# A change to a kernel

A Trainium2 kernel in raw Bass. Each change is traced through the code before it is run; then its result is given, and at the end why.

## The inputs

From the reference program:

~~~python
D_MODEL = 1024
BATCH = 1
SEQ = 512
DEPTH = 1
DEC_BATCH = 8
DEC_SEQ = 4
PAST_LEN = 1024
PAGE_SIZE = 128
D_MIX = D_MODEL
D_A = D_MIX // 4
G_A = 4
GD_A = D_A // G_A
CHUNK = 128
HEAD_DIM = 64
H_B = (D_MIX - D_A) // HEAD_DIM
D_B = H_B * HEAD_DIM
D_IN = 2 * D_A + 3 * D_B
DILATED = ((128, 1), (512, 4), (2048, 16))
WIN_MAX = max(w for w, _ in DILATED)
QBLK = 128
ROT_DIM = HEAD_DIM // 4
ROPE_THETA = 500000.0
PEER_HEADS = 8
N_KEYS = 128
N_EXPERTS = N_KEYS * N_KEYS
D_KEY = 256
DK_HALF = D_KEY // 2
TOPK = 16
TOK_BLK = 256
EPS = 1e-6
NEG = -1e30
kernel_name = "hybrid_gmlp_dilated_peer_step"
_drawn_inputs = setup_inputs
def setup_inputs(seed: int = 0) -> dict:
    key = jax.random.key(seed)
    ks = jax.random.split(key, 20)
    buf = min(WIN_MAX, PAST_LEN)
    f32 = jnp.float32
    nrm = lambda k, shape, sc: jax.random.normal(k, shape, f32) * sc
    return {
        "x_prompt": nrm(ks[0], (BATCH, SEQ, D_MODEL), 1.0),
        "x_sample": nrm(ks[1], (DEC_BATCH, DEC_SEQ, D_MODEL), 1.0),
        "cache_k_win": nrm(ks[2], (DEPTH, DEC_BATCH, buf, H_B, HEAD_DIM), 1.0),
        "cache_v_win": nrm(ks[3], (DEPTH, DEC_BATCH, buf, H_B, HEAD_DIM), 1.0),
        "attn_norm": 1.0 + nrm(ks[4], (DEPTH, D_MODEL), 0.02),
        "w_in": nrm(ks[5], (DEPTH, D_MODEL, D_IN), D_MODEL ** -0.5),
        "ln_v_g": 1.0 + nrm(ks[6], (DEPTH, D_A), 0.02),
        "ln_v_b": nrm(ks[7], (DEPTH, D_A), 0.02),
        "w_s": nrm(ks[8], (DEPTH, G_A, CHUNK, CHUNK), CHUNK ** -0.5),
        "b_s": 1.0 + nrm(ks[9], (DEPTH, G_A, CHUNK), 0.1),
        "w_out": nrm(ks[10], (DEPTH, D_MIX, D_MODEL), D_MIX ** -0.5),
        "ffn_norm": 1.0 + nrm(ks[11], (DEPTH, D_MODEL), 0.02),
        "peer_w_q": nrm(ks[12], (DEPTH, D_MODEL, PEER_HEADS * D_KEY), D_MODEL ** -0.5),
        "peer_sub_keys": nrm(ks[13], (DEPTH, PEER_HEADS, 2, N_KEYS, DK_HALF), DK_HALF ** -0.5),
        "peer_u": nrm(ks[14], (DEPTH, N_EXPERTS, D_MODEL), D_MODEL ** -0.5),
        "peer_v": nrm(ks[15], (DEPTH, N_EXPERTS, D_MODEL), 0.25),
        "final_norm": 1.0 + nrm(ks[16], (D_MODEL,), 0.02),
    }
def setup_inputs(seed=0):
    import zlib
    import numpy as np
    out = dict(_drawn_inputs(seed))
    spreads = {}
    factors = {'attn_norm': 2.829,
     'ln_v_g': 19.484,
     'ln_v_b': 20.205,
     'ffn_norm': 9.695,
     'final_norm': 23.367}
    for name, (base, spread) in spreads.items():
        noise = np.random.default_rng([zlib.crc32(name.encode()), seed]).standard_normal(out[name].shape)
        drawn = base * np.exp(spread * noise) if base else spread * noise
        out[name] = __import__('jax').numpy.asarray(drawn.astype(out[name].dtype))
    for name, factor in factors.items():
        out[name] = (out[name] * factor).astype(out[name].dtype)
    return out
~~~

## The kernel

This version passes the check below. Parts that the changes do not touch are left out, as marked.

~~~python
import math
from contextlib import ExitStack
import numpy as np
import concourse.bass as bass
from concourse import mybir
from concourse.alu_op_type import AluOpType as ALU
ACT = mybir.ActivationFunctionType
AX = mybir.AxisListType
F32 = mybir.dt.float32
U32 = mybir.dt.uint32
P = 128
D = 1024
KD = D // P
# ... lines 14 to 38 left out
GROWS = SROWS // NCG
HEADS = 8
NKEYS = 128
TOPK = 16
SLOTS = HEADS * TOPK
UR, VR, XR = 6, 12, 6
DG = 4
RING = 3
GROUPS = P // NSAMP
LINKS = 12
STEPS = [HEADS] * (NT - 1) + [HEADS // GROUPS]
FIRST = [sum(STEPS[:t]) for t in range(NT)]
NSTEP = sum(STEPS)
# ... lines 52 to 59 stand in the diff
          y_p, y_s, k_p, v_p, k_s, v_s, gv_s):
    ctx = ExitStack()
    with ctx:
        def sb(name, n, dt=F32):
            return ctx.enter_context(nc.sbuf_tensor(name, [P, n], dt))
        def sem(name):
            return ctx.enter_context(nc.semaphore(name))
        area_w = sb("area_w", 16384)
        area_r = sb("area_r", 14720)
        area_t = sb("area_t", KD * TOK)
        area_x = sb("area_x", NT * D)
        area_v = sb("area_v", 6400)
        area_c = sb("area_c", 3328)
        def cut(area, a, *dims):
            n = math.prod(dims)
            v = area[:, a:a + n]
            if len(dims) == 2:
                v = v.rearrange("p (a b) -> p a b", a=dims[0])
            if len(dims) == 3:
                v = v.rearrange("p (a b c) -> p a b c", a=dims[0], b=dims[1])
            return v
        PIECE = KD * 512
        w_o_half = [cut(area_w, (1 + i) * PIECE, KD // 2, D) for i in range(2)]
        WQ = KD * 2 * P
        wq_first = [cut(area_w, h * WQ, KD, 2 * P) for h in range(2 * RING)] + [cut(area_v, DB, KD, 2 * P), cut(area_x, 5 * HALF, KD, 2 * P)]
        kc = [cut(area_w, (1 + s) * PIECE, PAIRS, CK) for s in range(2)]
        VC_SPLIT = 3
        vc_even = cut(area_w, 0, CK // P, DB)
        vc_odd = [cut(area_v, NT * DB, VC_SPLIT, DB), cut(area_c, 1408, CK // P - VC_SPLIT, DB)]
        w_o_cols = [cut(area_w, (1 - c) * PIECE, KD, 512) for c in range(2)]
        wq_ring = [cut(area_w, 2 * PIECE + a, KD, 2 * P) for a in (0, WQ, 2 * WQ + D)]
        s_rest = cut(area_w, 0, NT - 1, HEADS, 2 * NKEYS)
        x_first = cut(area_w, RING * PIECE, D)
        s_first = cut(area_w, RING * PIECE + D, HEADS, 2 * NKEYS)
        cand = cut(area_w, RING * PIECE + 3 * D, TOPK * TOPK)
        cand_left = cut(area_w, RING * PIECE + 3 * D + 256, TOPK * TOPK)
        hot = cut(area_w, RING * PIECE + 3 * D + 512, 2 * TOPK * TOPK).rearrange("p (c i j) -> p c i j", c=2, i=TOPK)
# ... lines 97 to 103 stand in the diff
        h_stage = u_ring
        xn_first = u_ring[UR - 1]
        featT = cut(area_t, 0, KD, TOK)
        x_tile = [x_first] + [cut(area_x, t * D, D) for t in range(1, NT)]
        SR = 4
        k_stage = [cut(area_x, (s if s < 2 else s + 3) * HALF, HALF) for s in range(2 * NT)]
        q_stage = [cut(area_x, s * HALF, HALF) for s in (2, 3, 4, 12, 9, 10, 11, 8)]
        rope_a, rope_b = [cut(area_v, NT * DB - 2 * 3 * 96 + s * 3 * 96, 3 * 96) for s in range(2)]
        q_stage_first = [cut(area_r, 2 * PAIRS * TOK + (UR - 1) * D + s * HALF, HALF) for s in range(2)]
        q_col_first = [cut(area_x, 2 * HALF + c * P, P) for c in range(2)]
        REST = TOK - P
        q_col_rest = [cut(area_x, c * REST, REST) for c in range(2)]
        score = [cut(area_x, s * SCOLS, SCOLS) for s in range(SR)]
        probT = [cut(area_x, SR * SCOLS + s * 512, 512) for s in range(2)]
        score_first = [cut(area_r, 2 * PAIRS * TOK + s * P, P) for s in range(SR)]
        probT_first = [cut(area_r, 2 * PAIRS * TOK + (SR + s) * P, P) for s in range(4)]
        probT_pair = [cut(area_r, 2 * PAIRS * TOK + (SR + 2 * s) * P, 2 * P) for s in range(2)]
# ... lines 121 to 127 left out
        xn_tile = [xn_first] + [cut(area_v, (t - 1) * D, D) for t in range(1, NT)]
        y_junk = cut(area_v, NT * D, D)
# ... lines 130 to 142 left out
        wd = [cut(area_c, g * D, D) for g in range(3)] + [cut(area_v, (NT - 1) * D, D)]
        diag = [cut(area_c, s * P, P) for s in range(DG)]
        eye_samp = cut(area_c, D, NSAMP)
        w_col = cut(area_c, D + P, SLOTS)
        bent = cut(area_c, D + 2 * P, SLOTS)
        den = cut(area_v, (NT + 1) * D, NSTEP)
        eid_samp = cut(area_c, 3072, SLOTS)
        gate_samp = cut(area_c, 3200, SLOTS)
        gain = sb("gain", D)
# ... lines 152 to 158 left out
        tops_all = sb("tops", SLOTS)
# ... lines 160 to 162 left out
        eid = sb("eid", 2 * SLOTS, U32)
        eidx = sb("eidx", SLOTS)
        eidT = sb("eidT", 2 * SLOTS, U32)
        gate = sb("gate", SLOTS)
        gate_grp = sb("gate_grp", NSAMP)
        hid_two = sb("hid", 2 * SLOTS)
        hid = [hid_two[:, s * SLOTS:(s + 1) * SLOTS] for s in range(2)]
# ... lines 170 to 175 left out
        both = rtu[:, 0:2 * TOPK], rt[:, 2 * TOPK:4 * TOPK]
# ... lines 177 to 181 left out
        bank = [ctx.enter_context(nc.psum_tensor(f"bank{i}", [P, 2, 512], F32)) for i in range(4)]
        def half(i):
            return bank[i // 2][:, i % 2, :]
# ... lines 185 to 187 left out
        x_cur = wide(1, D)
# ... lines 189 to 208 left out
        p_turned, pT_ready, pv_done, att_ready = sem("p_turned"), sem("pT_ready"), sem("pv_done"), sem("att_ready")
# ... lines 210 to 216 left out
        u_landed = [sem(f"u_landed{s}") for s in range(UR)]
        v_landed = [sem(f"v_landed{s}") for s in range(VR)]
        x_landed = [sem(f"x_landed{s}") for s in range(XR)]
# ... lines 220 to 224 left out
        u_free, v_free = sem("u_free"), sem("v_free")
# ... lines 226 to 228 left out
        eid_ready, eidx_ready, eid_samp_ready = sem("eid_ready"), sem("eidx_ready"), sem("eid_samp_ready")
        eid_turned, eidT_ready = sem("eid_turned"), sem("eidT_ready")
# ... lines 231 to 251 left out
        def out_half(u):
            return half(u % 3) if u < NC else half((u - NC) % 2)
# ... lines 254 to 259 left out
        ATT, GROUP = [], []
        for pr in range(PAIRS):
            GROUP.append([len(ATT), len(ATT) + 1])
            ATT += [(2 * pr, 0), (2 * pr + 1, 0)]
        NG0, NU0 = len(GROUP), len(ATT)
        n_pairs = PAIRS * (NT - 2)
        for i in range(n_pairs):
            pr, t = i // (NT - 2), 1 + i % (NT - 2)
            GROUP.append([len(ATT), len(ATT) + 1])
            ATT += [(2 * pr, t), (2 * pr + 1, t)]
            if i % 2 == 1 and i // 2 < NB:
                GROUP.append([len(ATT)])
                ATT.append(("s", i // 2))
        NG = len(GROUP)
        samp_at = {b: ATT.index(("s", b)) for b in range(NB)}
        samp_group = {b: GROUP.index([samp_at[b]]) for b in range(NB)}
        NORMED = [sum(ATT[i][0] != "s" for i in range(u + 1)) for u in range(len(ATT))]
        def grouped(t):
            return t == SAMP
        def span(u):
            return (P, (u[1] + 1) * P) if u[0] != "s" else (NCG * CG, SCOLS)
        def score_of(u):
            return score_first[u % SR] if u < NU0 else score[u % SR]
        def prob_of(u):
            return probT_first[u % 4] if u < NU0 else probT[u % 2]
        def score_psum(u, n):
            return half(u % 2)[:, 0:n] if ATT[u][0] != "s" else wide(0, n)
        U_OF = [SLOTS] * (NT - 1) + [SLOTS // GROUPS]
        U_END = [sum(U_OF[:t + 1]) for t in range(NT)]
# ... lines 289 to 295 stand in the diff
        def tile_of(i):
            return next(t for t in range(NT) if i < U_END[t])
        N_ITER = NG - NG0 + 3
        ROOM = [1 if t == SAMP else {"uv": 10, "q": 6, "k": 6, "v": 8}[CHUNKS[c][0]] for c, t in UNITS[NC:]]
        def dots_by_unit(u):
            return DOTS_FIRST + (DOTS_PROJ - DOTS_FIRST) * sum(ROOM[:u - NC + 1]) // sum(ROOM)
        def dots_in_group(i, j):
            if not NG0 <= i < NG:
                return 0
            sample = ATT[GROUP[i][0]][0] == "s"
            before = i + 1 < NG and ATT[GROUP[i + 1][0]][0] == "s"
            if j == 0:
                return 2 if sample else 1
# ... lines 309 to 336 left out
        def _(sp):
# ... lines 338 to 364 left out
            for m in range(RING, NC):
                sp.wait_ge(proj_done, units_through(m - RING))
                load_w(m)
                if m == RING:
                    sp.dma_start(gain[:], gains[0:1, :].broadcast_to([P, D])).then_inc(gain_in, 16)
# ... lines 370 to 380 left out
            sp.dma_start(gain[:], gains[1:2, :].broadcast_to([P, D])).then_inc(gain_in, 16)
# ... lines 382 to 423 left out
            for b in range(NB):
# ... lines 425 to 429 left out
                else:
                    sp.wait_ge(route_link, HEADS * LINKS)
# ... lines 432 to 438 left out
            sp.wait_ge(pv_done, len(ATT))
# ... lines 440 to 447 left out
            sp.dma_start(gain[:], gains[2:3, :].broadcast_to([P, D])).then_inc(gain_in, 16)
# ... lines 449 to 458 left out
        def _(pe):
            pe.wait_ge(ident_in, 16)
            def turn(out, src, n):
                return pe.transpose(out, src, ident[0:n, 0:n])
            def keep_clock(n):
                for _ in range(n):
                    pe.matmul(half(7)[:, 0:P], ident[:], ident[:], start=True, stop=True)
            def turn_h(t):
# ... lines 467 to 475 left out
                for k in range(KD):
                    mm = turn(bank[b][:, k // 4, (k % 4) * P:(k % 4) * P + n], src[0:n, k * P:(k + 1) * P], n)
                mm.then_inc(h_turned, 1)
            def turn_qk(i):
# ... lines 480 to 485 left out
                for j in range(3):
                    mm = turn(half(4 + i % 2)[:, j * P:j * P + n], src[0:n, j * P:(j + 1) * P], n)
                mm.then_inc(qk_turned, 1)
            def mix(t):
# ... lines 490 to 494 left out
                for g in range(GA):
                    lhs = w_s[:, g * P:(g + 1) * P] if t < SAMP else w_sb[0:n, g * NSAMP:(g + 1) * NSAMP]
                    mm = pe.matmul(half(6 + t % 2)[0:n, g * HD:(g + 1) * HD], lhs, vn[0:n, t, g * HD:(g + 1) * HD],
# ... lines 498 to 528 left out
            def turn_gated(t):
# ... lines 530 to 533 left out
                for k in range(2):
                    mm = turn(half(6 + t % 2)[:, k * P:k * P + n], u_tok[0:n, t, k * P:(k + 1) * P], n)
                mm.then_inc(g_turned, 1)
            def scores(u):
                unit = ATT[u]
                sample = unit[0] == "s"
                if u >= 1 and (sample or ATT[u - 1][0] == "s"):
                    pe.wait_ge(masked, u)
                elif u >= 2:
                    pe.wait_ge(masked, u - 1)
                if not sample:
                    h, t = unit
                    r0, pr = HD * (h % 2), h // 2
                    n = (t + 1) * P
                    mm = pe.matmul(score_psum(u, n), qT[r0:r0 + HD, pr, t * P:(t + 1) * P], kT[r0:r0 + HD, pr, 0:n],
                                   start=True, stop=True)
                else:
                    b = unit[1]
                    pe.wait_ge(qb_ready, b + 1)
                    pe.wait_ge(kc_in[b % 2], 16 * (b // 2 + 1))
                    for lo, hi, src in ((0, 512, kc[b % 2][:, :, 0:512]), (512, CK, kc[b % 2][:, :, 512:CK]),
                                        (CK, SCOLS, kT[:, :, SEQ:TOK])):
                        for i in range(2):
                            for g in range(NCG):
                                pr = 2 * g + i
                                mm = pe.matmul(wide(0, D)[CG * g:CG * g + CG, lo:hi],
                                               q_blk[b % 2][:, pr * CG:(pr + 1) * CG],
                                               src[:, pr, :], start=(i == 0), stop=(i == 1))
                mm.then_inc(scored, 1)
            def turn_probs(u):
                r, n = span(ATT[u])
                if ATT[u][0] != "s":
                    pe.wait_ge(normed, NORMED[u])
                else:
# ... lines 568 to 570 left out
                for j, a in enumerate(range(0, n, P)):
                    w = min(P, n - a)
                    if ATT[u][0] != "s":
                        mm = turn(half(4 + u % 2)[0:w, j * r:(j + 1) * r], score_of(u)[0:r, a:a + w], r)
                    else:
                        rows = ident[0:r, 0:r].rearrange("p (g w) -> p g w", w=CG)[:, :, 0:GROWS]
                        out = half(4 + u % 2)[0:w, j * SROWS:(j + 1) * SROWS].rearrange("p (g w) -> p g w", w=GROWS)
                        mm = pe.matmul(out, score_of(u)[0:r, a:a + w], rows, start=True, stop=True)
                mm.then_inc(p_turned, 1)
            def outputs(us):
# ... lines 581 to 584 left out
                u, unit, out = us[0], ATT[us[0]], half(6 + us[0] % 2)
                if unit[0] != "s":
                    t = unit[1]
                    for j in range(t + 1):
                        for u in us:
                            h = ATT[u][0]
                            r0 = HD * (h % 2)
                            mm = pe.matmul(half(6 + u % 2)[r0:r0 + HD, 0:P], v_tok[:, j, h * HD:(h + 1) * HD],
# ... lines 593 to 613 left out
            def turn_outputs(u):
                pe.wait_ge(o_copied, ATT[u][1] + 1)
                for c in range(2):
                    mm = turn(half(6 + u % 2)[:, c * OROWS:(c + 1) * OROWS], o_stage[0:OROWS, c * P:(c + 1) * P], OROWS)
                mm.then_inc(o_turned, 1)
            def attend(lo, hi):
                def group(i):
                    return GROUP[i] if lo <= i < hi else []
                for i in range(lo, hi + 3):
                    for u in group(i):
                        scores(u)
                    for u in group(i - 3):
                        if ATT[u][0] == "s":
                            turn_outputs(u)
                    for u in group(i - 1):
# ... lines 629 to 634 stand in the diff
                    pe.wait_ge(pT_ready, 2 * (g - 1))
                for j, u in enumerate(GROUP[g]):
                    turn(half(4 + g % 2)[:, j * P:(j + 1) * P], score_of(u)[:, 0:P], P).then_inc(p_turned, 1)
            def output_pair(g):
                pe.wait_ge(pT_ready, 2 * g + 2)
                if g >= 2:
                    pe.wait_ge(att_ready, 2 * (g - 1))
                for j, u in enumerate(GROUP[g]):
                    h = ATT[u][0]
                    pe.matmul(half(6 + g % 2)[HD * j:HD * j + HD, 0:P], v_tok[:, 0, h * HD:(h + 1) * HD],
                              prob_of(u), start=True, stop=True).then_inc(pv_done, 1)
            def project_first(k):
                m = KD // 2
# ... lines 648 to 651 left out
                for c in range(2):
                    mm = pe.matmul(half(2 + c), featT[:, k, 0:P], w_o_half[k // m][:, k % m, c * 512:(c + 1) * 512],
# ... lines 654 to 656 left out
            def attend_first():
                for i in range(NG0 + 3):
                    if i < NG0:
                        for u in GROUP[i]:
                            scores(u)
                    if 1 <= i <= NG0:
                        turn_pair(i - 1)
                    if 2 <= i <= NG0 + 1:
# ... lines 665 to 667 left out
            def project_out(t, c, tokens=0):
# ... lines 669 to 672 left out
                ps = half(4 + c)
                def w(k, lo, hi):
                    return w_o_cols[c][:, k, lo - c * 512:hi - c * 512]
                for k in range(KD):
                    if k == KD // 2:
                        weigh_first(tokens)
# ... lines 679 to 690 left out
                weigh_first(tokens)
            made = [0]
            def weigh_first(n):
                for j in range(made[0], made[0] + n):
                    weigh(j)
                made[0] += n
            def turn_xn(t):
# ... lines 698 to 701 left out
                for i in range(2):
# ... lines 703 to 707 left out
                    for k in range(4):
                        f = (i * 4 + k) * P
                        mm = turn(half(6 + i)[:, k * P:k * P + n], src[0:n, f:f + P], n)
                    mm.then_inc(xn_turned, 1)
            def queries(i, tokens=0):
                for c in range(2):
                    half_queries(i, c, tokens)
            def half_queries(i, c, tokens=0):
                h = JOBS[i][0]
                a, n = job_tokens(i)
                w = wq_first[h] if i < HEADS else wq_ring[(i - HEADS) % 3]
                if i < HEADS:
                    pe.wait_ge(wq_in[h], 16)
                else:
                    pe.wait_ge(wq_again[(i - HEADS) % 3], 16 * ((i - HEADS) // 3 + 1))
                if i >= 1:
                    pe.wait_ge(q_copied[c], i)
                for k in range(KD):
                    mm = pe.matmul(half(4 + c)[:, 0:n], w[:, k, c * P:(c + 1) * P], featT[:, k, a:a + n],
                                   start=(k == 0), stop=(k == KD - 1))
                    if k == KD - 1:
# ... lines 729 to 735 stand in the diff
                    pe.wait_ge(q_copied[c], i + 1)
                for t in ts:
                    a, n = TILES[t]
                    k = score_at[t, h]
                    if k >= 2:
                        pe.wait_ge(s_ready, k - 1)
                    for c in range(2):
                        col = q_col_first[c] if i < HEADS else q_col_rest[c][:, a - first:a - first + n]
# ... lines 744 to 753 stand in the diff
            def start_sum(t):
                n = TILES[t][1]
                if t >= 2:
                    pe.wait_ge(acc_read, t)
                for c in range(2):
                    mm = pe.matmul(acc[0:n, c, :], ident[0:n, 0:n], x_tile[t][0:n, c * 512:(c + 1) * 512],
                                   start=(t != 1), stop=False, skip_group_check=True)
                return mm
            def weigh(j):
                s, c, g = j % VR, j // GROUPS, j % GROUPS
                pe.wait_ge(v_landed[s], 16 * (j // VR + 1))
                for e in range(2):
                    mm = pe.matmul(acc[CG * g:CG * g + CG, e, :], wd[g][:, c * CG:c * CG + CG],
                                   v_ring[s][:, e * 512:(e + 1) * 512], start=False, stop=False, skip_group_check=True)
                mm.then_inc(v_free, 1)
            def add_slot(t, j):
                i = X_END[t - 1] + j
                s, n = x_slot(i), TILES[t][1]
                pe.wait_ge(x_landed[s], 16 * (i // XR + 1))
                pe.wait_ge(diag_ready, by_pe(i) + 1)
                for c in range(2):
                    mm = pe.matmul(acc[0:n, c, :], diag[by_pe(i) % DG][:, 0:n], x_ring[s][:, D + c * 512:D + (c + 1) * 512],
# ... lines 776 to 797 left out
            key_scores(0)
            turn_h(2)
            for h in range(1, HEADS):
# ... lines 801 to 803 left out
                else:
                    key_scores(h - 1)
# ... lines 806 to 808 left out
            key_scores(HEADS - 1)
            pe.wait_ge(hT_ready, NT)
            pe.wait_ge(s_ready, HEADS)
            for u in range(NC, len(UNITS) + 2):
                if u < len(UNITS):
                    project(u)
                for i in TURN_AT.get(u, ()):
                    turn_qk(i)
                for t in range(1, NT):
                    if u == MIX_AT[t]:
                        mix(t)
            for t in range(1, NT):
                turn_gated(t)
            pe.wait_ge(qkT_ready, len(QK))
            pe.wait_ge(gT_ready, NT)
# ... lines 824 to 830 stand in the diff
            start_sum(0)
            pe.wait_ge(wd_ready, 1)
            pe.wait_ge(w_out_again[1], 16)
            project_out(1, 1, 4)
            for t in range(2, NT + 1):
                if t < NT:
                    project_out(t, 0, 4)
                    project_out(t, 1, 4)
                turn_xn(t - 1)
                weigh_first(4)
            pe.wait_ge(xnT_ready, 2 * NT)
            pe.wait_ge(x2_ready, 2 * NT)
# ... lines 843 to 849 stand in the diff
                if t > 1:
                    start_sum(t)
                else:
                    pe.wait_ge(acc_read, 1)
                for j in range(U_OF[t]):
                    if X_END[t - 1] + j not in BY_DVE:
                        add_slot(t, j)
                    if t == 1 and job_part(j):
                        i, p = job_part(j)
                        if p < 2:
                            half_queries(i, p)
                        else:
                            key_scores(i)
# ... lines 863 to 866 left out
        def _(act):
# ... lines 868 to 870 left out
            def root(t, what, k, done):
                n = TILES[t][1]
                act.wait_ge(what, k + 1)
                nc.scalar.activation(rms[0:n, t:t + 1], ssq[0:n, t:t + 1], ACT.Sqrt, scale=1.0 / D,
# ... lines 875 to 891 left out
            def copy_qkT(i):
# ... lines 893 to 897 left out
                src = half(4 + i % 2)[:, 0:3 * P].rearrange("p (k n) -> p k n", k=3)[:, :, 0:n]
# ... lines 899 to 933 left out
            def copy_gT(t):
                a, n = TILES[t]
                act.wait_ge(g_turned, t + 1)
                src = half(6 + t % 2)[:, 0:2 * P].rearrange("p (k n) -> p k n", k=2)[:, :, 0:n]
                copy(featT[:, 0:2, a:a + n], src).then_inc(gT_ready, 1)
            def exps(u):
                r, n = span(ATT[u])
# ... lines 941 to 944 left out
            def copy_pT(u):
                r, n = span(ATT[u])
# ... lines 947 to 949 left out
                if ATT[u][0] != "s":
                    copy(prob_of(u)[:, 0:n], half(4 + u % 2)[:, 0:n]).then_inc(pT_ready, 1)
                else:
                    m = CK // P * SROWS
                    copy(prob_of(u)[:, 0:m], half(4 + u % 2)[:, 0:m])
                    copy(prob_of(u)[0:NEWK, m:m + SROWS], half(4 + u % 2)[0:NEWK, m:m + SROWS]).then_inc(pT_ready, 1)
# ... lines 956 to 964 left out
            def attend(lo, hi):
                def group(i):
                    return GROUP[i] if lo <= i < hi else []
                for i in range(lo, hi + 3):
                    for u in group(i - 3):
                        if ATT[u][0] == "s":
# ... lines 971 to 975 left out
                    for u in group(i - 2):
                        if ATT[u][0] != "s":
# ... lines 978 to 980 left out
                    for u in group(i):
                        if ATT[u][0] == "s" and ATT[u][1] + 2 < NB:
                            sample_queries(ATT[u][1] + 2)
                    if i - NG0 == TOPS_ATT:
                        exp_tops(0)
            def copy_pair(g):
# ... lines 987 to 989 left out
                copy(probT_pair[g % 2], half(4 + g % 2)[:, 0:2 * P]).then_inc(pT_ready, 2)
            def store_pair(g):
                act.wait_ge(pv_done, 2 * g + 2)
                copy(featT[:, 2 + g, 0:P], half(6 + g % 2)[:, 0:P]).then_inc(att_ready, 2)
            def attend_first():
                for i in range(NG0 + 2):
                    if i < NG0:
                        for u in GROUP[i]:
                            exps(u)
                    if 1 <= i <= NG0:
# ... lines 1000 to 1002 left out
            def stage_sample(u):
                act.wait_ge(pv_done, u + 1)
                act.wait_ge(summed_up, u + 1)
                nc.scalar.activation(o_stage[0:OROWS, :], half(6 + u % 2)[0:OROWS, 0:DB // NCG], ACT.Copy,
                                     scale=att[0:OROWS, 4 * (u % (2 * SR)) + 3:4 * (u % (2 * SR)) + 4]).then_inc(o_copied, 1)
            def store_sample(u):
                b = ATT[u][1]
                act.wait_ge(o_turned, b + 1)
                for g in range(NCG):
                    for s in range(2):
                        a = g * CG + s * NS
                        w = OROWS + 2 * NS
                        src = half(6 + u % 2)[HD * s:HD * s + HD, a:a + 2 * w].rearrange("p (r w) -> p r w", w=w)
# ... lines 1016 to 1018 left out
            def store_heads(u):
                h, t = ATT[u]
                r0 = HD * (h % 2)
                act.wait_ge(pv_done, u + 1)
                copy(featT[r0:r0 + HD, 2 + h // 2, t * P:(t + 1) * P],
                     half(6 + u % 2)[r0:r0 + HD, 0:P]).then_inc(att_ready, 1)
# ... lines 1025 to 1032 left out
            def copy_xnT(t):
                a, n = TILES[t]
                for i in range(2):
                    act.wait_ge(xn_turned, 2 * t + i + 1)
                    src = half(6 + i).rearrange("p (k n) -> p k n", k=4)[:, :, 0:n]
# ... lines 1038 to 1041 left out
            def copy_half_q(i, c):
# ... lines 1043 to 1047 left out
                copy(dst, half(4 + c)[:, 0:n]).then_inc(q_copied[c], 1)
            def copy_s(i):
                h, ts = JOBS[i]
                for t in ts:
# ... lines 1052 to 1054 left out
                    copy(s_of(t, h), half(6 + k % 2)[0:TILES[t][1], 0:2 * NKEYS], scale).then_inc(s_ready, 1)
            def read_out(t):
                n = TILES[t][1]
                for c in range(2):
                    act.wait_ge(out_done, 2 * t + c + 1)
                    for g, (lo, hi) in enumerate(OUT_COLS if t == SAMP else ((0, 512),)):
                        ins = copy(x_tile[t][0:n, c * 512 + lo:c * 512 + hi], half(4 + c)[CG * g:CG * g + n, 0:hi - lo])
                    ins.then_inc(x2_ready, 1)
            def exp_tops(t):
                n = TILES[t][1]
                act.wait_ge(route_link, (t + 1) * HEADS * LINKS)
                nc.scalar.activation(tops[0:n], tops[0:n], ACT.Exp).then_inc(tops_exped, 1)
            def exp_head(k):
                h = k % HEADS
                act.wait_ge(route_link, (k + 1) * LINKS)
                nc.scalar.activation(tops[:, h, :], tops[:, h, :], ACT.Exp,
                                     accum_out=den[:, k - HEADS:k - HEADS + 1]).then_inc(head_exped, 1)
            def gelu():
                act.wait_ge(u_free, UR + SLOTS)
                nc.scalar.activation(hid[0], hid[0], ACT.Gelu).then_inc(gelu_done, 1)
            def copy_weights():
                act.wait_ge(w_turned, 1)
                act.wait_ge(wz, GROUPS)
                for g in range(GROUPS):
                    ins = copy(wd[g][:, 0:D:CG + 1], half(7)[:, CG * g:CG * (g + 1)])
# ... lines 1080 to 1098 left out
            def read_sum(t):
                n = TILES[t][1]
                if t == 0:
                    act.wait_ge(v_free, VR + V_OF[0])
# ... lines 1103 to 1106 left out
            def square_y(t):
# ... lines 1108 to 1114 left out
                nc.scalar.activation(rms[0:n, t:t + 1], ssq[0:n, t:t + 1], ACT.Sqrt, scale=1.0 / D,
# ... lines 1116 to 1165 left out
            attend(NG0, NG)
            gelu()
            act.wait_ge(pv_done, len(ATT))
            act.wait_ge(v_out, 16 * (NT + 1))
            act.wait_ge(masked, len(ATT))
            for g in range(GROUPS):
                clear(g)
            copy_weights()
            for t in range(1, NT + 1):
                if t < NT:
                    read_out(t)
                    square_x2(t)
                if t >= 2:
                    copy_xnT(t - 1)
            copy_q(HEADS)
            for i in range(HEADS + 1, HEADS + JOBS_AHEAD):
                copy_s(i - 1)
# ... lines 1183 to 1188 stand in the diff
            ins.then_inc(eye_ready, 1)
            for t in range(1, NT):
                for j in range(U_OF[t]):
                    if t == SAMP and j == 0:
                        act.wait_ge(eye_ready, 1)
                    weigh_slot(t, j)
                    if t == 1 and j >= 4 and job_part(j - 4) and job_part(j - 4)[1] < 2:
# ... lines 1196 to 1203 stand in the diff
                        exp_head(FIRST[t] + j // TOPK + 1)
                    if t == SAMP - 1 and j == SLOTS - TOPK + 4:
                        exp_tops(SAMP)
                if t < SAMP:
                    read_sum(t)
            load_table(ACT.Sqrt)
            square_y(SAMP)
        @block.vector
        def _(dve):
            made_ops = [0]
            vec = nc.vector
            def then(ins):
# ... lines 1216 to 1273 left out
                    [P, 3, nh, hi - lo]) for lo, hi in ((0, 16), (16, 24), (24, 32))]
                by_cos, by_sin = [r.rearrange("p (t h d) -> p t h d", t=3, h=nh) for r in (rope_a, rope_b)]
                vec.tensor_tensor(by_cos, xr[:, :, :, 0:16], cos, ALU.mult)
                vec.tensor_tensor(by_sin[:, :, :, 0:8], xr[:, :, :, 8:16], minus, ALU.mult)
                then(vec.tensor_tensor(by_sin[:, :, :, 8:16], xr[:, :, :, 0:8], plus, ALU.mult))
                vec.tensor_tensor(xr[:, :, :, 0:16], by_cos, by_sin, ALU.add).then_inc(roped, 3)
            def gate_u(t):
                n = TILES[t][1]
                dve.wait_ge(mixed_done, t + 1)
                b0 = 0 if t < SAMP else GA
                out = half(6 + t % 2)[0:n, 0:DA]
                ps = out.rearrange("p (g d) -> p g d", g=GA)
                then(vec.tensor_tensor(ps, ps, bs[0:n, b0:b0 + GA].unsqueeze(2).to_broadcast([n, GA, HD]), ALU.add))
                u3 = u_tok[0:n, t, :]
                vec.tensor_tensor(u3, u3, out, ALU.mult).then_inc(gated, 1)
            def mask_max(u):
                unit = ATT[u]
                r, n = span(unit)
                st = att[:, 4 * (u % (2 * SR)):4 * (u % (2 * SR)) + 4]
                dve.wait_ge(scored, u + 1)
                if u >= SR:
                    dve.wait_ge(p_turned, u - SR + 1)
                def negated(out, scores, counts, least):
                    return vec.tensor_tensor_reduce(out=out, in0=scores, in1=counts, scale=-1.0, scalar=3e38,
                                                    op0=ALU.add, op1=ALU.min, accum_out=least)
                if unit[0] != "s":
                    negated(score_of(u)[:, 0:n], score_psum(u, n), logc[:, 512 - n:512], st[:, 0:1]).then_inc(masked, 1)
                else:
                    b = unit[1]
                    negated(score_of(u)[0:r, 0:CK], wide(0, CK)[0:r], smask[0:r, :], st[0:r, 1:2])
                    then(negated(score_of(u)[0:r, CK:n], wide(0, n)[0:r, CK:n], snew[0:r, b, :], st[0:r, 3:4]))
                    vec.tensor_tensor(st[0:r, 0:1], st[0:r, 1:2], st[0:r, 3:4], ALU.min).then_inc(masked, 1)
            def normalise(u):
                r, n = span(ATT[u])
# ... lines 1308 to 1310 left out
                if ATT[u][0] == "s":
# ... lines 1312 to 1329 left out
            def add_x(t):
                n = TILES[t][1]
                for c in range(2):
                    dve.wait_ge(out_done, 2 * t + c + 1)
                    xh = x_tile[t][0:n, c * 512:(c + 1) * 512]
                    vec.tensor_tensor(xh, xh, half(2 + c)[0:n, :], ALU.add).then_inc(x2_ready, 1)
            def route(k):
                t, h = k // HEADS, k % HEADS
                n = TILES[t][1]
                def linked(j):
                    wait_apart(dve, route_link, k * LINKS + j)
# ... lines 1341 to 1408 left out
                if t == 0:
# ... lines 1410 to 1413 left out
                    vec.tensor_scalar(eidx[0:n, h * TOPK:(h + 1) * TOPK], e, 2.0, 1.0, ALU.mult, ALU.add).then_inc(eidx_ready, 1)
                elif t < SAMP:
                    a = (t % 2) * SLOTS + h * TOPK
# ... lines 1417 to 1419 left out
            def to_groups(dst, src):
                m = SLOTS // GROUPS
# ... lines 1422 to 1429 left out
                then(vec.reciprocal(rden8[0:n, :], den8[0:n, :]))
                then(vec.tensor_tensor(out, tops[0:n], rden8[0:n, :].unsqueeze(2).to_broadcast([n, HEADS, TOPK]), ALU.mult))
                if t == SAMP:
                    to_groups(gate_grp, gate_samp).then_inc(samp_gates, 1)
            def finish_head(k):
                t, h = k // HEADS, k % HEADS
                d = den[:, k - HEADS:k - HEADS + 1]
                dve.wait_ge(head_exped, k - HEADS + 1)
                if k >= 2 * HEADS:
                    dve.wait_ge(col_ready, (k - 2 * HEADS + 1) * TOPK)
                vec.reciprocal(d, d).then_inc(summed_den, 1)
                wait_apart(dve, summed_den, k - HEADS + 1)
# ... lines 1442 to 1448 stand in the diff
                ins = to_groups(eid[:, a:a + NSAMP], eid_samp)
                then(ins)
                dve.sem_inc(eid_ready, STEPS[SAMP])
            def set_x(t):
                if t >= 1:
                    dve.wait_ge(u_free, UR + SLOTS)
                if t >= 2:
                    dve.wait_ge(hid_ready, X_END[t - 1])
                if t < SAMP:
                    ins = vec.tensor_copy(x_cur, xn_tile[t])
                else:
                    for g in range(GROUPS):
                        ins = vec.tensor_copy(x_cur[g * NSAMP:(g + 1) * NSAMP, :], xn_tile[t][0:NSAMP, :])
                then(ins)
            def routings(ks):
                for k in ks:
                    yield from route(k)
                    yield
            def go_on(links, n=HEADS * NT * LINKS):
                for _ in range(n):
                    if next(links, SLOTS) == SLOTS:
                        break
            made_dots = [0]
            def dots_to(end):
                while made_dots[0] < end:
                    i = made_dots[0]
                    made_dots[0] += 1
                    s = i % UR
                    dve.wait_ge(u_landed[s], 16 * (i // UR + 1))
                    vec.tensor_tensor_reduce(out=u_ring[s], in0=u_ring[s], in1=x_cur, scale=1.0, scalar=0.0,
                                             op0=ALU.mult, op1=ALU.add,
                                             accum_out=hid[0][:, i:i + 1]).then_inc(u_free, 1)
            def dot(t, j):
                i = X_END[t - 1] + j
                s = x_slot(i)
                dve.wait_ge(x_landed[s], 16 * (i // XR + 1))
                u = x_ring[s][:, 0:D]
                vec.tensor_tensor_reduce(out=u, in0=u, in1=x_cur, scale=1.0, scalar=0.0, op0=ALU.mult, op1=ALU.add,
                                         accum_out=hid[t % 2][:, j:j + 1]).then_inc(hid_ready, 1)
            def add_rows(i):
# ... lines 1489 to 1492 left out
                vec.scalar_tensor_tensor(out=x, in0=x_ring[s][:, D:2 * D], scalar=w_col[:, i:i + 1], in1=x,
# ... lines 1494 to 1526 left out
            attend(0, NG0, lambda i, j: None)
# ... lines 1528 to 1534 left out
            for i in range(2):
                dve.wait_ge(xn_turned, i + 1)
                scale_turned(half(6 + i), 4 * i, 1).then_inc(xnT_ready, 1)
# ... lines 1538 to 1540 left out
            go_on(route(0))
            dve.wait_ge(h_turned, NT)
            dve.wait_ge(xn_turned, 2)
            dve.sem_inc(u_free, UR)
            links = route(1)
            for i in range(DOTS_FIRST):
                dots_to(i + 1)
                go_on(links, 1)
            go_on(links)
            for u in range(NC, len(UNITS)):
# ... lines 1551 to 1562 left out
                if u - NC in ROUTE_PROJ:
                    go_on(links)
                    links = route(ROUTE_PROJ[u - NC])
                while made_dots[0] < dots_by_unit(u):
                    go_on(links, 1)
                    dots_to(made_dots[0] + 1)
                    go_on(links, 1)
            go_on(links)
            dve.wait_ge(k_out, 16 * 2 * NT)
            dve.wait_ge(qkT_ready, len(QK))
            for s in range(2):
                vec.memset(q_blk[s], 0.0).then_inc(qz, 1)
            links = [iter(())]
            def experts_between(i, j):
                if j == 0 and i - NG0 in ROUTE_ATT:
# ... lines 1578 to 1583 stand in the diff
                for _ in range(dots_in_group(i, j)):
                    dots_to(min(made_dots[0] + 1, SLOTS))
                    go_on(links[0], 1)
            attend(NG0, NG, experts_between)
# ... lines 1588 to 1602 stand in the diff
                    ks = ROUTE_STEP.get(g, [])
                    links = routings(ks)
                    for i in range(TOPK):
                        dot(t, h * TOPK + i)
                        if X_END[t - 1] + h * TOPK + i - 2 in BY_DVE:
                            add_rows(h * TOPK + i - 2)
                        if i == 3 and HEADS + 2 <= g + 1 < HEADS * SAMP:
# ... lines 1610 to 1619 stand in the diff
                    if g == 30:
                        sample_indices()
                if t < SAMP:
                    set_x(t + 1)
            finish_y(SAMP)
        @block.gpsimd
        def _(pool):
            def const(dst, src, landed):
                nc.gpsimd.dma_start(dst, src).then_inc(landed, 16)
            pool.wait_ge(w_in_sem[0], 16)
            const(rope.rearrange("p (t c) -> p t c", t=NT)[:, 0:SAMP, :],
                  rope_c[0:SEQ, :].rearrange("(t p) c -> p t c", p=P), first_in)
            const(lngb, ln_gb.rearrange("(o a) d -> o a d", o=1).broadcast_to([P, 2, DA]), first_in)
# ... lines 1633 to 1642 left out
            const(blockm[0:NSAMP, :], blockm_c, consts_in)
            const(smask[0:NCG * CG, :], smask_c, consts_in)
            const(snew[0:NCG * CG], snew_c, consts_in)
            def gather(ring, s, table, where, landed):
                nc.gpsimd.indirect_dma_start(
                    out=ring[s], out_offset=None, in_=table,
                    in_offset=bass.IndirectOffsetOnAxis(ap=where, axis=0)).then_inc(landed[s], 16)
            single = uv_tab.rearrange("e (two d) -> (e two) d", two=2)
            def gather_u(i):
                if i % TOPK == 0:
                    pool.wait_ge(eid_ready, i // TOPK + 1)
                pool.wait_ge(u_free, i + 1)
                gather(u_ring, i % UR, single, eid[:, i:i + 1], u_landed)
# ... lines 1656 to 1662 stand in the diff
                i = X_END[t - 1] + j
                if j % TOPK == 0:
                    pool.wait_ge(eid_ready, U_END[t - 1] // TOPK + j // TOPK + 1)
                if i < XR:
                    pool.wait_ge(v_free, V_OF[0] + 2 * i + 2)
                else:
                    if i - XR in BY_DVE:
                        pool.wait_ge(x_added, BY_DVE.index(i - XR) + 1)
                    else:
                        pool.wait_ge(x_free, by_pe(i - XR) + 1)
                a = (t % 2) * SLOTS + j
                gather(x_ring, x_slot(i), uv_tab, eid[:, a:a + 1], x_landed)
            for i in range(U_END[0]):
                gather_u(i)
            for j in range(V_OF[0]):
# ... lines 1678 to 1709 left out
def kernel(x_prompt, x_sample, cache_k_win, cache_v_win, attn_norm, w_in, ln_v_g, ln_v_b, w_s, b_s, w_out,
# ... lines 1711 to 1719 left out
    arrays = dict(
        x_p=f(x_prompt)[0], x_s=f(x_sample).reshape(NSAMP, D),
# ... lines 1722 to 1730 left out
    outs = dict(y_p=(SEQ, D), y_s=(NSAMP, D), k_p=(SEQ, DB), v_p=(SEQ, DB), k_s=(NSAMP, DB), v_s=(NSAMP, DB),
# ... lines 1732 to 1743 left out
    return (y_p.reshape(1, SEQ, D), y_s.reshape(NB, NS, D),
            k_p.reshape(1, 1, SEQ, NH, HD), v_p.reshape(1, 1, SEQ, NH, HD),
            k_s.reshape(1, NB, NS, NH, HD), v_s.reshape(1, NB, NS, NH, HD), gv_s.reshape(1, NB, NS, DA))
~~~

## The check

Each version is built for the chip and then run in the instruction-level simulator with its race detector on. The run must end, and the outputs must be finite and agree with the reference within bounds. A version can fail by a data race, a semaphore race, a deadlock, NaN or inf, wrong values, a read of memory that it has not written, or a refusal by the build. The simulator fills memory that was never written with NaN and refuses most reads of bytes that still belong to an earlier tile. The race detector takes semaphore waits and drains, with what follows from them, as order. Queue order serves between TensorE's matmuls and transposes, except in the row-tile case below; on another engine it does not order a compute instruction's write after an earlier compute instruction's read, whatever the distance. It also counts as data races, when nothing orders them, two engines on one PSUM bank and 32-partition quadrant, reads included; two matmuls from different row tiles of one tiling mode into one bank and quadrant; and two Pool instructions in which different Q7 cores both read or both write the same 16 partitions, the cores being counted from each operand's start partition. A wait on an engine's compute instruction covers its earlier compute instructions. Most reads of SBUF or PSUM bytes last written under another tensor's name are refused, padding included.

## Change 1, to the kernel above

~~~diff
--- before.py
+++ after.py
@@ -52,8 +52,8 @@
 DOTS_FIRST, DOTS_PROJ = 16, 84
 ROUTE_PROJ = {1: 2, 7: 3, 13: 4, 20: 5}
 ROUTE_ATT = {1: 6, 7: 7}
-ROUTE_STEP = {8: [9, 10]} | {g: [g + 2] for g in range(9, 24)} | {g: [2 * g - 22, 2 * g - 21] for g in range(24, 31)}
-TOPS_ATT = 16
+ROUTE_STEP = {g: [g + 2] for g in range(8, 24)} | {g: [2 * g - 22, 2 * g - 21] for g in range(24, 31)}
+TOPS_ATT, TURN_EID_ATT, COPY_EID_ATT = 16, 18, 20
 JOBS_AHEAD = 3
 def build(nc, x_p, x_s, k_cache, v_cache, gains, gain_cols, w_in, ln_gb, w_sT, b_sT, w_out, w_q, keysT, uv_tab,
           ident_c, logc_c, smask_c, snew_c, rope_c, iota_c, tril_c, blockm_c,
@@ -97,7 +97,7 @@
         qT = cut(area_r, 0, PAIRS, TOK)
         kT = cut(area_r, PAIRS * TOK, PAIRS, TOK)
         u_ring = [cut(area_r, 2 * PAIRS * TOK + s * D, D) for s in range(UR)]
-        v_ring = [cut(area_r, s * D, D) for s in range(VR - UR)] + u_ring
+        v_ring = u_ring + [cut(area_r, s * D, D) for s in range(VR - UR)]
         x_ring = ([cut(area_r, s * 2 * D, 2 * D) for s in range(XR // 2)]
                   + [cut(area_r, 2 * PAIRS * TOK + s * 2 * D, 2 * D) for s in range(XR // 2)])
         keys = cut(area_r, 2 * PAIRS * TOK + UR * D, 2 * HEADS * NKEYS)
@@ -289,7 +289,7 @@
         V_OF = [n for _, n in TILES]
         X_END = [U_END[t] - U_END[0] for t in range(NT)]
         def x_slot(i):
-            return (i + 4) % XR
+            return (i + 1) % XR
         BY_DVE = [h * TOPK + j for h in range(HEADS - JOBS_AHEAD) for j in (4, 5, 9, 10)]
         def by_pe(i):
             return i - sum(d < i for d in BY_DVE)
@@ -629,6 +629,8 @@
                         turn_probs(u)
                     if group(i - 2):
                         outputs(group(i - 2))
+                    if i - NG0 == TURN_EID_ATT:
+                        turn_eid()
             def turn_pair(g):
                 pe.wait_ge(normed, 2 * g + 2)
                 if g >= 2:
@@ -729,7 +731,7 @@
                         mm.then_inc(q_done[c], 1)
                     if k % 4 == 3:
                         weigh_first(tokens)
-            def key_scores(i, tokens=0):
+            def key_scores(i):
                 h, ts = JOBS[i]
                 first = TILES[ts[0]][0]
                 for c in range(2):
@@ -744,10 +746,9 @@
                         ps = half(6 + k % 2)[0:n, c * NKEYS:(c + 1) * NKEYS]
                         mm = pe.matmul(ps, col, keys[:, (2 * h + c) * NKEYS:(2 * h + c + 1) * NKEYS], start=True, stop=True)
                     mm.then_inc(s_done, 1)
-                    weigh_first(min(tokens, V_OF[0] - made[0]))
             def turn_eid():
                 pe.wait_ge(eidx_ready, HEADS)
-                turn(half(6)[:, 0:P], eidx[:], P).then_inc(eid_turned, 1)
+                turn(half(6)[:, 3 * P:4 * P], eidx[:], P).then_inc(eid_turned, 1)
             def turn_weights():
                 pe.wait_ge(w_ready, 1)
                 turn(half(7)[:, 0:P], hid[0], P).then_inc(w_turned, 1)
@@ -824,7 +825,6 @@
             pe.wait_ge(proj_read, len(UNITS))
             attend(NG0, NG)
             pe.wait_ge(att_ready, len(ATT))
-            turn_eid()
             pe.wait_ge(w_out_again[0], 16)
             project_out(1, 0)
             turn_weights()
@@ -843,7 +843,7 @@
             queries(HEADS, 4)
             for i in range(HEADS + 1, HEADS + JOBS_AHEAD):
                 queries(i, 4)
-                key_scores(i - 1, 2)
+                key_scores(i - 1)
             key_scores(HEADS + JOBS_AHEAD - 1)
             weigh_first(V_OF[0] - made[0])
             for t in range(1, NT):
@@ -1183,6 +1183,7 @@
                 copy_q(i)
             copy_s(HEADS + JOBS_AHEAD - 1)
             exp_head(HEADS)
+            exp_head(HEADS + 1)
             read_sum(0)
             for g in range(GROUPS):
                 ins = copy(eye_samp[CG * g:CG * (g + 1), :], ident[CG * g:CG * (g + 1), CG * g:CG * (g + 1)])
@@ -1196,8 +1197,6 @@
                         copy_half_q(*job_part(j - 4))
                     if t == 1 and j >= 1 and job_part(j - 1) and job_part(j - 1)[1] == 2:
                         copy_s(job_part(j - 1)[0])
-                    if t == 1 and j == TOPK - 3:
-                        exp_head(HEADS + 1)
                     if j == 5:
                         square_y(t - 1)
                     if j % TOPK == 1 and HEADS + 2 <= FIRST[t] + j // TOPK + 1 < HEADS * SAMP:
@@ -1442,7 +1441,7 @@
                 vec.tensor_scalar(gate[:, h * TOPK:(h + 1) * TOPK], tops[:, h, :], d, None, ALU.mult).then_inc(head_gated, 1)
             def copy_eidT():
                 dve.wait_ge(eid_turned, 1)
-                vec.tensor_copy(eidT[:, 0:SLOTS], half(6)[:, 0:P]).then_inc(eidT_ready, 1)
+                vec.tensor_copy(eidT[:, 0:SLOTS], half(6)[:, 3 * P:4 * P]).then_inc(eidT_ready, 1)
             def sample_indices():
                 dve.wait_ge(eid_samp_ready, HEADS)
                 a = (SAMP % 2) * SLOTS
@@ -1578,6 +1577,8 @@
                     go_on(links[0])
                     links[0] = route(ROUTE_ATT[i - NG0])
                 go_on(links[0], 1)
+                if j == 0 and i - NG0 == COPY_EID_ATT:
+                    copy_eidT()
                 if j == 1 and i - NG0 == TOPS_ATT:
                     go_on(links[0])
                     finish_gates(0)
@@ -1588,15 +1589,15 @@
             dots_to(SLOTS)
             dve.wait_ge(pv_done, len(ATT))
             dve.sem_inc(v_free, VR)
-            copy_eidT()
             weights()
             for t in range(1, NT):
                 norm_x2(t)
             dve.wait_ge(xn_ready, 2)
             set_x(1)
-            go_on(route(HEADS))
+            go_on(routings([HEADS, HEADS + 1]))
             dve.wait_ge(w_turned, 1)
             finish_head(HEADS)
+            finish_head(HEADS + 1)
             for t in range(1, NT):
                 for h in range(STEPS[t]):
                     g = FIRST[t] + h
@@ -1610,10 +1611,8 @@
                             finish_head(g + 1)
                         if g == HEADS * SAMP - 1 and i == 8:
                             finish_gates(SAMP)
-                        if i >= TOPK - LINKS - 1 or g == HEADS:
+                        if i >= TOPK - LINKS - 1:
                             go_on(links, len(ks))
-                        if g == HEADS and i == TOPK - 2:
-                            finish_head(HEADS + 1)
                     go_on(links)
                     if h == 1:
                         finish_y(t - 1)
@@ -1656,7 +1655,10 @@
             def gather_v(j):
                 if j == 0:
                     pool.wait_ge(eidT_ready, 1)
-                pool.wait_ge(v_free, j + 1)
+                if j < UR:
+                    pool.wait_ge(u_free, UR + max(i for i in range(SLOTS) if i % UR == j) + 1)
+                else:
+                    pool.wait_ge(v_free, j + 1)
                 tok = (j % GROUPS) * NSAMP + j // GROUPS
                 gather(v_ring, j % VR, single, eidT[:, tok:tok + 1], v_landed)
             def gather_both(t, j):
~~~

### Trace

1. The hunks in order.
- Constants: route 9 leaves step 8, and `TURN_EID_ATT = 18` and `COPY_EID_ATT = 20` appear.
- `v_ring`: its first six slots become `u_ring`, and area_r 0..6143 (old qT/kT) becomes slots 6..11.
- `x_slot`: `(i + 4) % XR` becomes `(i + 1) % XR`.
- PE `attend`: `turn_eid()` is called inside the loop. `key_scores` loses its weighing. `turn_eid` writes `half(6)[:, 3 * P:4 * P]`. The call after `attend` goes.
- Act: `exp_head(HEADS + 1)` moves before `read_sum(0)`.
- DVE: `copy_eidT` reads the new columns and moves into `experts_between`. Routes 8 and 9 run together, and `finish_head(HEADS + 1)` moves up.
- Pool: `gather_v` for j < 6 waits on `u_free` instead of `v_free`.

2. Constants. With 4 prompt tiles and one sample tile, NT = 5, SAMP = 4, STEPS = [8, 8, 8, 8, 2] and FIRST[1] = 8. Step 8 now routes 10, step 9 routes 11, step 23 routes 25, step 24 routes 26 and 27, and step 30 routes 38 and 39. Route 9 comes from `go_on(routings([HEADS, HEADS + 1]))`. Every route still occurs once and in order, so the `route_link` counts keep their meaning.

3. Could the ring permutation let an x gather overwrite a row still to be weighed? The last v rows are j = 116..127, in slots 8, 9, 10, 11, 0, 1, 2, 3, 4, 5, 6, 7. An x slot spans two v slots. X slots 0, 1, 2 lie on v slots 6/7, 8/9, 10/11; x slots 3, 4, 5 lie on v slots 0/1, 2/3, 4/5. `(i + 1) % 6` for i = 0..5 gives 1, 2, 3, 4, 5, 0, exactly the order of freeing. For i = 0 the wait is `v_free` at 130, which is 12 + 118 rows, so rows 116 and 117 are weighed. For i = 5 it is 140, all 128. This closes.

4. Could `gather_v` with j < 6 overwrite a u row before its dot? The last u index per slot is 126 for j = 0, 127 for j = 1, 122 for j = 2 and 125 for j = 5. The waits are `u_free` at 133, 134, 129 and 132. DVE first adds UR = 6, and each dot adds one at completion, so 133 means that dot 126 is done. `u_free` ends at 134, so the largest wait can be met.

5. Could an early `weigh(0)` increment `v_free` before DVE adds VR? The PE program waits `wd_ready` before its first weighing. That follows `copy_weights`, which waits `w_turned`; `turn_weights` waits `w_ready`; and `weights()` follows `dve.sem_inc(v_free, VR)`. The increments are therefore ordered. Slots 6..11 still need `v_free` at 7..12, which only that increment supplies, and it comes after `pv_done` at len(ATT), so attention has finished with qT and kT.

6. Could routing 9 early deadlock? Route 9 needs the scores of job 9. PE issues `queries(9)`, `key_scores(8)`, `queries(10)`, `key_scores(9)`; Act issues `copy_s(8)`, a copy of q 9, `copy_s(9)`. These precede `exp_head(HEADS)`. `exp_head(9)` waits `route_link` at 120, which DVE reaches before it waits on `head_exped`. The weighings removed from `key_scores` are made up by `weigh_first(V_OF[0] - made[0])`. No cycle is visible.

7. Operands of the moved transpose: `eidx` is a [128, 128] float tile, and the destination is 128 columns of a 512-column half. `eidx_ready` at 8 needs route 7, which starts at relative step 7 and is drained at the latest at step 16 by `go_on(links[0])`. PE waits at 18 and DVE copies at 20, so the values exist and no deadlock follows.

8. The attention groups fix who owns half(6). PAIRS = 6 and NU0 = 12. From NG0 on, groups come in threes up to relative group 23: two pairs and one sample, five units. Relative groups 15, 16, 17, 18, 19, 20 are units (37, 38), (39, 40), (41), (42, 43), (44, 45), (46). Units use `half(6 + u % 2)`, so unit 40 uses half(6), 41 uses half(7) and 42 uses half(6).

9. Would later outputs overwrite the turned indices before the copy? After relative step 18, PE next writes half(6) for unit 42, in `outputs(group(18))` at step 20. That write stays in columns 0:P, so columns 384..511 keep their data. Its bank order against DVE's read depends on where `normalise` stands in DVE's `attend`, which is left out. If `normalise(45)` follows the copy, `turn_probs` of group 19 carries the order to PE. This point stays open.

10. Is half(6) idle when PE issues `turn_eid` at relative step 18? The iteration ends with `outputs(group(i - 2))`, which is group 16, units 39 and 40. Next comes `if i - NG0 == TURN_EID_ATT: turn_eid()`. Its only wait is `pe.wait_ge(eidx_ready, HEADS)`, which concerns DVE's route 7.

11. Act reads unit 40 with `act.wait_ge(pv_done, u + 1)`, that is 41, then copies `half(6 + u % 2)[r0:r0 + HD, 0:P]`. Relative group 16 is pair number 11, so pr = 3 and unit 40 is head 7, with r0 = 64. Act therefore reads half(6), partitions 64..127, columns 0..127. `turn_eid` writes half(6), partitions 0..127, columns 384..511. The two share the 2 KiB bank and quadrants 2 and 3.

12. Does anything order them? Act's read starts once the outputs of unit 40 are complete, and the transpose is the next PE work after those outputs. `att_ready`, raised by Act's copy, is not awaited in `turn_eid`. The removed call stood after `pe.wait_ge(att_ready, len(ATT))`, which had supplied that order. The wait on `eidx_ready` can have been satisfied since step 16 or earlier and says nothing about Act's copy. Choosing columns 384..511 avoids overwriting unit 40's data but not the bank: the Trainium skill's PSUM page says that two engines colliding on one bank and quadrant raise the error even at disjoint columns. The suspicion stands.

13. Some lines of `outputs` are left out (593 to 613). Only a trailing wait there on Act's copy of the same unit could rescue the order, and no printed line shows one.

14. Ranking: the ring, the gather waits and the early routing all close. The unordered Act read of unit 40 in half(6) against the PE transpose comes at relative step 18, ahead of the open question at step 20. Neither leads to wrong counts or a hang beforehand. The forecast is a data race, as a PSUM bank conflict on half(6).

Verdict before the run: it fails with a data race (chance of passing: 14 in 100).

### Result

The version failed with a data race.

~~~text
PsumBankConflict: PSUM bank conflict (core 0): Activation READ(bank3) and the earlier PE WRITE(bank3) both use PSUM bank 6, partitions 64-95, and nothing orders them: the earlier instruction is PE instruction #1145 and engine Activation is only synchronized with PE instructions through #1144.
Prior Instruction I-1746 :  PE Matmult wait:S[eidx_ready]>=8 out=[dt.float32@bank3_set+384:[[1024, 128], [1, 128]]] in=[dt.float32@ident_set:[[128, 128], [1, 128]], dt.float32@eidx_set:[[128, 128], [1, 128]]] start_tensor_calc=True stop_tensor_calc=True is_transpose=True tile_size=(128, 128) tile_position=(0, 0)  update:S[eid_turned]++1
Current Instruction I-5060 : ACT Activation wait:S[pv_done]>=41 out=[dt.float32@area_t_set+281632:[[4352, 64], [1, 128]]] in=[dt.float32@bank3_set+65536:[[1024, 64], [1, 128]], 0, 1, 0] func=ActivationFunctionType.Copy  update:S[att_ready]++1
~~~

## Trying a fix

Steps 10 to 12 found this fault. Instruction #1145 is `turn_eid`, writing bank 6; I-5060 is Activation's copy of unit 40, `pv_done` at 41, and only PE instructions through #1144 are ordered before it. PE needs `att_ready` at 41. Step 9's open order, unit 42's outputs after `copy_eidT`, gets a wait too.

~~~diff
--- before.py
+++ after.py
@@ -628,7 +628,10 @@
                     for u in group(i - 1):
                         turn_probs(u)
+                    if i - NG0 == COPY_EID_ATT:
+                        pe.wait_ge(eidT_ready, 1)
                     if group(i - 2):
                         outputs(group(i - 2))
                     if i - NG0 == TURN_EID_ATT:
+                        pe.wait_ge(att_ready, GROUP[i - 2][-1] + 1)
                         turn_eid()
             def turn_pair(g):
~~~

Relative group 16 ends with unit 40, so the first wait is for 41, and Activation's copy depends only on PE work already issued. The second wait keeps unit 42's write behind DVE's read of the turned indices. The new risk is a deadlock, if left-out lines make DVE reach `copy_eidT` only after something that needs the outputs of step 20; the likely order avoids it. A further fault in the ring or routing changes could also have been hidden. Chance of passing: 82 in 100.

The patched version passed the check.

The run confirms that the two waits together satisfy the check; the patched version was not run on a chip. The wait on `att_ready` cures the reported fault and keeps the early transpose, but PE can no longer start it while Act's copy runs. The wait on `eidT_ready` was not tested alone and may be unneeded. The forecast guessed at left-out lines for the order of DVE and Act; no deadlock appeared.

## Why change 1 failed

The deciding rule is printed in the check and on the Trainium skill's PSUM page: two engines on one bank and quadrant need order, disjoint columns included. Before the change, `pe.wait_ge(att_ready, len(ATT))` supplied it for `turn_eid()` by waiting for every such copy. By that page a chip whose accesses overlap raises `PSUM_COLLISION` and the read mostly returns wrong data (not run).

The trace in hindsight. The forecast was right, and steps 10 to 12 decided it. Step 13's doubt about the left-out lines of `outputs` is settled: no wait there rescues the order. Step 9's doubt, DVE's copy from `half(6)` against unit 42's outputs, is not settled for the failing version, since the reported pair was met first; the patched version orders those two by its wait on `eidT_ready`. Steps 5 and 6 lean partly on left-out lines, such as the body of `weights()` and the making of `wd_ready`; the passing run finds no fault in them.

To carry over. When a TensorE write to a PSUM bank is moved earlier, list every other engine's pending read or write of that bank and quadrant, whatever the columns, and find the wait that the old place supplied for each. Each of them needs a wait, or an order that follows from waits, at the new place too.
